# A change to a kernel

A Trainium2 kernel in Tile. Each change is traced through the code before it is run; then its result is given, and at the end why.

## The inputs

From the reference program:

~~~python
D_MODEL = 1024
BATCH = 1
SEQ = 512
DEPTH = 1
GRID_W = 64
CTX_LEN = 256
RMS_EPS = 1e-6
D_MIX = 2 * D_MODEL
HEAD_DIM = 64
SSD_WIDTH = D_MIX // 2
SSD_HEADS = SSD_WIDTH // HEAD_DIM
SSD_GROUPS = 4
SSD_HPG = SSD_HEADS // SSD_GROUPS
SSD_STATE = 128
SSD_CONV = 5
SSD_CHUNK = 128
SSD_CONV_DIM = SSD_WIDTH + 2 * SSD_GROUPS * SSD_STATE
HY_WIDTH = D_MIX - SSD_WIDTH
HY_HEADS = HY_WIDTH // HEAD_DIM
HY_ORDER = 2
HY_SHORT = 3
HY_EMB = 33
HY_BANDS = (HY_EMB - 1) // 2
HY_HIDDEN = 64
HY_TARGET = 1e-2
HY_FAST_DECAY = 0.3
HY_SLOW_DECAY = 1.5
HY_MAX_DECAY = math.log(HY_TARGET) / HY_FAST_DECAY
HY_MIN_DECAY = math.log(HY_TARGET) / HY_SLOW_DECAY
PEER_HEADS = 8
PEER_KEYS = 128
PEER_EXPERTS = PEER_KEYS * PEER_KEYS
PEER_TOPK = 16
PEER_DKEY = 256
PEER_BLOCK = 128
OFF_XBC = SSD_WIDTH
OFF_DT = OFF_XBC + SSD_CONV_DIM
OFF_HY = OFF_DT + 2 * SSD_HEADS
D_IN_PROJ = OFF_HY + (HY_ORDER + 1) * HY_WIDTH
DEPTH_2 = 2
N_EVEN = (DEPTH_2 + 1) // 2
N_ODD = DEPTH_2 // 2
def setup_inputs(seed=0):
    out = dict(first_inputs(seed))
    for name, value in second_inputs(seed + 1).items():
        if name != "x":
            out[name + "_2"] = value
    return out
def setup_inputs(seed=0):
    import zlib
    import numpy as np
    out = dict(_drawn_inputs(seed))
    spreads = {}
    factors = {'ssd_d': 2.803}
    for name, (base, spread) in spreads.items():
        noise = np.random.default_rng([zlib.crc32(name.encode()), seed]).standard_normal(out[name].shape)
        drawn = base * np.exp(spread * noise) if base else spread * noise
        out[name] = jnp.asarray(drawn.astype(out[name].dtype))
    for name, factor in factors.items():
        out[name] = (out[name] * factor).astype(out[name].dtype)
    return out
~~~

## The kernel

This version passes the check below. Parts that the changes do not touch are left out, as marked.

~~~python
# ... lines 1 to 4 stand in the diff
import concourse.tile as tile
from concourse import mybir
F32 = mybir.dt.float32
F32R = mybir.dt.float32r
BF = mybir.dt.bfloat16
I32 = mybir.dt.int32
U32 = mybir.dt.uint32
AF = mybir.ActivationFunctionType
OP = mybir.AluOpType
PSUM = bass.MemoryType.PSUM
DRAM = bass.MemoryType.DRAM
T = 512
TC = 256
D = 1024
STAGGER = 8
HALF = (slice(0, 256), slice(256, 512))
STEPS = 4 * (7 + 32)
NU = 56
def cm(v):
    v = np.asarray(v)
    n = -(-v.size // 128)
    o = np.zeros((n * 128,), v.dtype)
    o[:v.size] = v.ravel()
    return np.ascontiguousarray(o.reshape(n, 128).T)
def wlay(w, g=128, nch=1):
    k, n = w.shape
    kc = k // 128 // nch
    return np.ascontiguousarray(w.reshape(nch, kc, 128, n // g, g).transpose(3, 0, 2, 1, 4)).reshape(n // g * nch, 128, kc * g)
def pad_k(w, k):
    o = np.zeros((k, w.shape[1]), w.dtype)
    o[:w.shape[0]] = w
    return o
class Vecs:
    def __init__(self):
        self.cols, self.at, self.n = [], {}, 0
    def add(self, name, a):
        self.at[name] = (self.n, a.shape[1])
        self.n += a.shape[1]
        self.cols.append(a)
def f32r_round(a):
    b = np.ascontiguousarray(a.astype(np.float32)).view(np.uint32).astype(np.uint64)
    lsb = (b >> 12) & 1
    b = (b + 0x7FF + lsb) & 0xFFFFF000
    return b.astype(np.uint32).view(np.float32)
# ... lines 49 to 64 left out
def prep(inp):
# ... lines 66 to 107 left out
    a['pv'] = i['peer_v'][0].reshape(128, 128, 1024)
# ... lines 109 to 140 left out
    for at, x in parts:
        o[at:at + x.size, 0] = x
    return o
def prep2(a, i, v):
# ... lines 145 to 159 left out
    a['evout'] = wlay(i['ev_w_out_2'][0])
# ... lines 161 to 186 left out
    a['odout'] = wlay(i['od_w_out_2'][0])
# ... lines 188 to 195 left out
    same = (p[:, None] // 64) == (p[None, :] // 64)
# ... lines 197 to 200 left out
class Kern:
    def __init__(self, ctx, tc, ap, at, dbg=None):
        self.tc, self.nc, self.ap, self.at, self.dbg = tc, tc.nc, ap, at, dbg or {}
# ... lines 204 to 221 left out
    def v(self, name, j=None, n=1):
        s, w = self.at[name]
        if j is None:
# ... lines 225 to 244 left out
    def weights(self, src, first, n, f, last=None, l_eng=None):
        fs = f if isinstance(f, list) else [f]
        for i in range(first, first + n, 2):
            m = min(2, first + n - i)
            w = [fs[(i + q) % len(fs)] for q in range(m)]
            raw = self.wp.tile([128, 2, max(fs)], F32, name='wraw', bufs=2)
# ... lines 251 to 254 left out
                    self.nc.sync.dma_start(raw[:, q, 0:w[q]], src[i + q, :, 0:w[q]])
            for q in range(m):
                if last is not None and i + q == first + n - 1:
                    yield self.split(last, raw[:, q, 0:w[q]], 'wx')
                else:
                    yield self.wsplit(raw[:, q, 0:w[q]], l_eng)
    def wsplit(self, raw, l_eng=None):
        self.wn += 1
        if self.we is not None and self.wn % 3 == 0:
            return self.split(self.we, raw, 'we', l_eng=l_eng)
        return self.split(self.wp, raw, 'wd', bufs=2, l_eng=l_eng)
    def dense(self, src, first, n, kt, movs, evac, chunks=None, g=128, head=0, tail=0, last=None, l_eng=None, early=(0, 0)):
        for _ in self.dense_steps(src, first, n, kt, movs, evac, chunks, g, head, tail, last, l_eng, early):
            pass
    def dense_steps(self, src, first, n, kt, movs, evac, chunks=None, g=128, head=0, tail=0, last=None, l_eng=None, early=(0, 0)):
        chunks = chunks or [kt]
        ws = self.weights(src, first * len(chunks), n * len(chunks), [c * g for c in chunks], last, l_eng)
        def by_halves(n, done):
            w = [[next(ws) for _ in chunks] for _ in range(n)]
            (m, xh, xl), = movs
            pss = [self.mmps() for _ in range(n)] if done is None else None
            for half in HALF:
                for i in range(n):
                    ps = pss[i] if pss else self.mmps()
                    k = 0
                    for kc, (h, l) in zip(chunks, w[i]):
                        for q in range(kc):
                            s = slice(q * g, q * g + g)
                            self.mm3(ps[0:g, half], h[:, s], l[:, s], xh(k)[:, half], xl(k)[:, half], k == 0, k == kt - 1)
                            k += 1
                    if done:
                        done(i, ps[:, half], half)
            return pss
        if head:
            for i, ps in enumerate(by_halves(head, None)):
                evac(first + i, [ps])
                yield
        if early[0]:
            (m, xh, xl), = movs
            w = [next(ws) for _ in range(early[0])]
            pss = [self.mmps() for _ in w]
            for ks in (range(early[1]), range(early[1], kt)):
                for i, ((h, l), ps) in enumerate(zip(w, pss)):
# ... lines 298 to 305 stand in the diff
            k = 0
            for kc in chunks:
                h, l = next(ws)
                for (m, xh, xl), ps in zip(mv, pss):
                    for q in range(kc):
                        s = slice(q * g, q * g + g)
                        self.mm3(ps[0:g, 0:m], h[:, s], l[:, s], xh(k + q), xl(k + q), k + q == 0, k + q == kt - 1)
                k += kc
            evac(t, pss)
            yield
        if tail:
            by_halves(tail, lambda i, ps, half: evac(first + n - tail + i, [ps], half))
            yield
    def softplus(self, pool, x, out, tmpname, p, n):
        nc = self.nc
        t = [pool.tile([128, n], F32, name=f'{tmpname}{j}') for j in range(4)]
        ax, e, r, q = (u[:p] for u in t)
        nc.scalar.activation(ax, x, AF.Abs)
        nc.scalar.activation(e, ax, AF.Exp, scale=-1.0)
        nc.vector.tensor_scalar(r, e, 2.0, None, op0=OP.add)
        nc.vector.reciprocal(r, r)
        nc.vector.tensor_mul(e, e, r)
        nc.vector.tensor_mul(r, e, e)
        nc.vector.tensor_scalar(q, r, 2.0 / 15, 2.0 / 13, op0=OP.mult, op1=OP.add)
        for j in (11, 9, 7, 5, 3, 1):
            nc.vector.tensor_mul(q, q, r)
            nc.vector.tensor_scalar(q, q, 2.0 / j, None, op0=OP.add)
        nc.vector.tensor_mul(q, q, e)
        nc.vector.scalar_tensor_tensor(out, x, 0.0, q, op0=OP.max, op1=OP.add)
    def rstd_small(self, pool, ps, n, scale, eps, name):
        nc = self.nc
        v = pool.tile([128, n], F32, name=name + 'v')
        r = pool.tile([128, n], F32, name=name + 'r')
        t = pool.tile([128, n], F32, name=name + 't')
        nc.vector.tensor_scalar(v, ps, scale, eps, op0=OP.mult, op1=OP.add)
        nc.vector.tensor_scalar(r.bitcast(I32), v.bitcast(I32), -0.5, 1597463007.0, op0=OP.mult, op1=OP.add)
        for _ in range(3):
            nc.vector.tensor_mul(t, r, r)
            nc.vector.scalar_tensor_tensor(t, t, -0.5, v, op0=OP.mult, op1=OP.mult)
            nc.vector.scalar_tensor_tensor(r, t, 1.5, r, op0=OP.add, op1=OP.mult)
        return r
    def col_bcast(self, out, col, n):
        for c in range(n):
# ... lines 349 to 362 left out
            raw = self.wp.tile([128, 2, 1024], F32, name='wraw', bufs=2)
# ... lines 364 to 376 left out
    def ssd_rows(self, pool, fl, fc):
        nc = self.nc
        with self.tc.tile_pool(name='sr', bufs=1) as tp:
            raw = self.wp.tile([128, 2, 256], F32, name='wraw', bufs=2)
# ... lines 381 to 404 left out
            for dst, mf, mb in ((cum, self.le, self.ge), (rem, self.gt, self.lt)):
# ... lines 406 to 408 left out
                pv = ps[:, 0:192].rearrange('p (d c h) -> p c d h', d=2, c=6)
                dv = dst.rearrange('p c (d h) -> p c d h', d=2)
                if dst is cum:
                    nc.scalar.copy(dv, pv)
                else:
                    nc.scalar.activation(dv, pv, AF.Exp)
# ... lines 415 to 435 left out
    def conv(self, tp, ps, n, taps, bias, name, bufs=3):
# ... lines 437 to 448 left out
    def ssd_group(self, g, tp, R, more, got, mod):
# ... lines 450 to 459 left out
        def scaled(tab, c, d, name, bufs, eng=nc.gpsimd):
            o = tp.tile([128, 4, 64], F32, name=name, bufs=bufs)
            w = R[tab][:, c, 16 * d + 4 * g:16 * d + 4 * g + 4]
            eng.tensor_mul(o, xT(c), w[:, :, None].to_broadcast([128, 4, 64]))
# ... lines 464 to 466 left out
        for i in range(6):
            for d in range(2):
# ... lines 469 to 477 left out
                pv = ps[:, 0:256].rearrange('p (h d) -> p h d', h=4)
                if prev[d] is None:
                    nc.scalar.copy(new, pv)
                else:
                    dc = R['dec'][:, c, 16 * d + 4 * g:16 * d + 4 * g + 4]
                    nc.gpsimd.tensor_mul(new, prev[d], dc[:, :, None].to_broadcast([128, 4, 64]))
                    nc.vector.tensor_add(new, new, pv)
# ... lines 485 to 494 left out
        pv = ps.rearrange('p (c l) -> p c l', c=4)
        CBu = tp.tile([128, 4, 128], F32, name='CBu')
        CBl = tp.tile([128, 4, 128], F32, name='CBl')
        nc.vector.tensor_mul(CBu, pv, self.le[:, None, :].to_broadcast([128, 4, 128]))
        nc.vector.tensor_mul(CBl, pv, self.ge[:, None, :].to_broadcast([128, 4, 128]))
# ... lines 500 to 557 left out
    def ssd(self, tp, fl, fc, mod):
# ... lines 559 to 562 left out
        def evac(t, pss):
# ... lines 564 to 579 left out
        proj = self.dense_steps(self.ap['win'], 0, 24, 8, lambda t: [ml, mc] if t % 6 < 3 else [ml], evac)
        R = self.ssd_rows(tp, fl, fc)
        for _ in range(4):
# ... lines 583 to 586 left out
    def phase_a(self):
# ... lines 588 to 591 left out
        with tc.tile_pool(name='fl', bufs=1) as flp:
            with tc.tile_pool(name='fc', bufs=1) as fcp:
                self.mod(self.cst)
                with tc.tile_pool(name='xin', bufs=1) as xp, tc.tile_pool(name='hf', bufs=1) as hf:
# ... lines 596 to 600 left out
                    x = xp.tile([128, 8, T], F32, name='x')
                    c = xp.tile([128, 8, TC], F32, name='ctx')
                    sl, sc = Stat(self, xp, x, 1e-6, False), Stat(self, xp, c, 1e-6, False, ('csq', 'cqa', '', ''), n=TC)
                    for i in range(5):
# ... lines 605 to 609 left out
                        for _ in range(2 if i in (2, 3) else 1):
# ... lines 611 to 621 left out
                    for _ in filters:
                        pass
                with tc.tile_pool(name='ss', bufs=1) as ss:
                    self.ssd(ss, fl, fc, mod)
            with tc.tile_pool(name='hy', bufs=1) as hy:
# ... lines 627 to 641 left out
    def dft(self, tp, dst, src, cs):
        for _ in self.dft_steps(tp, dst, src, cs):
            pass
# ... lines 645 to 661 left out
    def long_conv(self, tp, u, K, out):
# ... lines 663 to 665 left out
        for half in range(2):
# ... lines 667 to 672 left out
            pv = ps.rearrange('p (i c) -> p i c', i=2)
            nc.scalar.copy(uh[:, o], pv)
            nc.vector.tensor_sub(ul[:, o], pv, uh[:, o].bitcast(F32))
            yield
        U = tp.tile([128, 2, 2, 512], F32, name='hyU', bufs=2)
# ... lines 678 to 681 left out
        K = K()
        uc, us, kc, ks = U[:, :, 0], U[:, :, 1], K[:, :, 0], K[:, :, 1]
        t2 = [tp.tile([128, 2, 512], F32, name=f'hyp{i}') for i in range(2)]
        nc.vector.tensor_mul(Y[:, :, 0], uc, kc)
        nc.gpsimd.tensor_mul(t2[0], us, ks)
        nc.vector.tensor_mul(Y[:, :, 1], uc, ks)
# ... lines 688 to 692 left out
        V = tp.tile([128, 2, 2, 512], F32, name='hyU', bufs=2)
# ... lines 694 to 741 left out
    def hy_filters(self, tp):
# ... lines 743 to 747 left out
        def transform(n, fh, fo):
            for cs in range(2):
                K = tp.tile([128, 2, 512], F32, name='hyK', bufs=2)
                yield from self.dft_steps(tp, K, lambda lt, cs: (fh[lt][:, cs], fo[lt][:, cs]), cs)
# ... lines 752 to 754 left out
        for n in range(8):
# ... lines 756 to 786 left out
            for _ in last:
                pass
            last = transform(n, fh, fo)
            yield
        for _ in last:
            pass
    def hy_chain(self, tp, s, u, K):
        nc = self.nc
        y = []
        yield from self.long_conv(tp, [u[s, 0, j] for j in range(2)], lambda: K[s, 0], y)
        pv = lambda a: a.rearrange('p (j e) -> p e j', e=2)
        po = lambda a: a.rearrange('p (e j) -> p e j', e=2)
        z = []
        for j in range(2):
            t1 = tp.tile([128, T], F32, name='hyt1', bufs=2)
            nc.vector.scalar_tensor_tensor(pv(t1), pv(u[s, 0, j]), self.v('hfb0', 2 * s + j), po(y[j]), op0=OP.mult, op1=OP.add)
# ... lines 803 to 807 left out
        for _ in range(3):
            yield
        y = []
        yield from self.long_conv(tp, z, lambda: K[s, 1], y)
        pst = self.mmps('sa', 2)
        for j in range(2):
            t1 = tp.tile([128, T], F32, name='hyt1', bufs=2)
            nc.vector.scalar_tensor_tensor(pv(t1), pv(z[j]), self.v('hfb1', 2 * s + j), po(y[j]), op0=OP.mult, op1=OP.add)
# ... lines 816 to 833 left out
    def hyena(self, tp, flp, fl, mod):
# ... lines 835 to 837 left out
        def evac(t, pss):
# ... lines 839 to 845 left out
        proj = self.dense_steps(self.ap['win'], 24, 24, 8, [(T, lambda k: fl[0][:, k], lambda k: fl[1][:, k])], evac, l_eng=nc.gpsimd)
        load_K(0, 0)
        for _ in range(6):
            next(proj)
        chains = [self.hy_chain(tp, s, u, K) for s in range(4)]
        tiles = {**{g: 1 for g in (5, 8, 31, 33, 36, 38)}, **{10 * p + g: 1 for p in (1, 2) for g in (1, 2, 4, 5, 7, 8)}}
        mix = self.mix_ssd(tp, flp)
        for g in range(60):
# ... lines 854 to 861 left out
            for _ in range(tiles.get(g, 0)):
# ... lines 863 to 867 left out
        for _ in mix:
            pass
    def mix_ssd(self, tp, flp):
# ... lines 871 to 880 left out
        def evac(t, pss):
# ... lines 882 to 885 left out
        for _ in self.dense_steps(ap['wout'], 0, 8, 8, [(T, lambda k: oh[:, k], lambda k: ol[:, k])], evac):
            yield
            yield
    def phase_b(self, r, xp):
        nc, tc, ap = self.nc, self.tc, self.ap
        self.WD = self.dram.tile([128, 16, 128, 32], F32, name='WD')
        with self.tc.tile_pool(name='wo', bufs=1) as wo:
# ... lines 893 to 900 left out
            st = Stat(self, wo, r, 1e-6, False, bufs=4)
            def evac(t, pss, s=slice(None)):
                t -= 8
                nc.vector.scalar_tensor_tensor(r[:, t, s], pss[0], self.M[:, 16 + t, 0:1], r[:, t, s], op0=OP.mult, op1=OP.add)
                st.tile(t, s)
            self.dense(ap['wout'], 8, 8, 8, [(T, lambda k: oh[k], lambda k: ol[k])], evac, tail=3)
# ... lines 907 to 909 left out
            f2 = st.halves(xp, gain, self.M[:, 24:32, 0])
        self.peer_select(f2)
        with self.tc.tile_pool(name='pd', bufs=1) as pd:
            st = Stat(self, pd, r, 1e-6, False)
            self.peer_dense(pd, f2, r, st)
            return st.halves(xp, self.v('final_norm'), None, True, 4.0 ** 0.25)
    def peer_select(self, f2):
        nc, tc, ap = self.nc, self.tc, self.ap
        mov = [(T, lambda k: f2[0][:, k], lambda k: f2[1][:, k])]
        self.geD = self.dram.tile([NU, 128, T], F32, name='geD')
        with self.tc.tile_pool(name='pk', bufs=1) as pk:
# ... lines 921 to 925 left out
            V = [pk.tile([128, 16, 16], F32, name=f'tkV{t}') for t in range(4)]
            I = [pk.tile([128, 16, 16], U32, name=f'tkI{t}') for t in range(4)]
            def evac(j, pss):
# ... lines 929 to 941 left out
            self.dense(ap['wq'], 0, 16, 8, mov, evac, head=3, l_eng=nc.gpsimd)
            steps = self.routing(pk, V, I, eT, io)
            for b, ge in self.peer_act(pk, f2, 0, NU):
# ... lines 945 to 947 left out
                for _ in range(-(-STEPS // NU)):
                    next(steps, None)
            for _ in steps:
                pass
            if 'eT' in self.dbg:
                self.out_dbg('eT', eT)
    def routing(self, tp, V, I, eT, io):
        nc = self.nc
        for t in range(4):
            yield from self.topk(tp, V[t], I[t], eT, t, io)
# ... lines 958 to 978 left out
        If = tp.tile([128, 8, 2, 16], F32, name='tkIf', bufs=2)
# ... lines 980 to 1037 left out
    def peer_dense(self, pd, f2, r, st):
# ... lines 1039 to 1043 left out
        for grp in order:
            W = pd.tile([128, 16, J, 32], F32, name='pW', bufs=2)
            nc.sync.dma_start(W, self.WD[:, :, J * grp:J * grp + J, :])
            tail = 3 if grp == order[-1] else 0
# ... lines 1048 to 1061 left out
            for i in range(0, J, 2):
                raw = self.wp.tile([128, 2, 1024], F32, name='wraw', bufs=2)
                nc.sync.dma_start(raw, ap['pv'][J * grp + i:J * grp + i + 2].rearrange('t p f -> p t f'))
# ... lines 1065 to 1070 left out
            early = [self.mmps() for _ in range(3)]
            for d in range(3):
                product(early[d], d, slice(0, T), range(J - 1))
            for n, half, d in [(0, slice(0, T), d) for d in range(8 - tail)] + [(1, h, d) for h in HALF for d in range(8 - tail, 8)]:
                ps = early[d] if d < 3 else self.mmps()[:, half]
# ... lines 1076 to 1080 left out
                if grp == order[-1]:
# ... lines 1082 to 1084 left out
                    st.tile(d, half if n else slice(None))
    def run(self, out):
        with self.tc.tile_pool(name='wp', bufs=1) as self.wp:
            self.phase_a()
            with self.tc.tile_pool(name='xp', bufs=1) as xp:
                self.we = xp
                r = xp.tile([128, 8, T], F32, name='r')
                x = self.phase_b(r, xp)
                self.phase_c(x, r, xp, out)
    def ffn(self, n, l, x, r, norm):
        nc = self.nc
        with self.tc.tile_pool(name='ffn', bufs=1) as fp:
            hid, gate = [], [None]
            def evac(t, pss):
                if t % 2 == 0:
                    gate[0] = fp.tile([128, T], F32, name='fg', bufs=2)
                    nc.scalar.activation(gate[0], pss[0], AF.Silu)
                else:
                    g = gate[0]
                    nc.vector.tensor_mul(g, g, pss[0])
                    hid.append(self.split(fp, g, f'fh{t}'))
            self.dense(self.ap[f'wi{n}{l}'], 0, 44, 8, [(T, lambda k: x[0][:, k], lambda k: x[1][:, k])], evac, head=3)
            st = Stat(self, fp, r, 1e-5, True)
            def evac2(t, pss, s=slice(None)):
                nc.vector.scalar_tensor_tensor(r[:, t, s], pss[0], 0.5, r[:, t, s], op0=OP.mult, op1=OP.add)
                st.tile(t, s)
            self.dense(self.ap[f'wo{n}{l}'], 0, 8, 22, [(T, lambda k: hid[k][0], lambda k: hid[k][1])], evac2, [8, 8, 6], tail=1, last=fp)
            return norm(st)
    def phase_c(self, x, r, xp, out):
        nc = self.nc
        for l in range(2):
            def norm(j):
                last = l == 1 and j == 2
                return lambda st: st.halves(xp, self.v(f'lg{l}{j}'), self.v(f'lb{l}{j}'), True, None if last else 4.0 ** 0.25, out if last else None)
            x = self.ffn(1, l, x, r, norm(0))
            self.out_dbg(f'a{l}', r)
            x = self.even(x, r, norm(1)) if l == 0 else self.odd(x, r, xp, norm(1))
            self.out_dbg(f'b{l}', r)
            x = self.ffn(2, l, x, r, norm(2))
            self.out_dbg(f'c{l}', r)
    def causal_conv(self, tp, ps, taps, bias, name, bufs):
        nc = self.nc
        k = len(taps)
        acc = tp.tile([128, T], F32, name=name, bufs=bufs)
        nc.scalar.activation(acc, ps, AF.Identity, scale=taps[k - 1], bias=bias)
        for d in range(1, k):
            nc.vector.scalar_tensor_tensor(acc[:, d:], ps[:, 0:T - d], taps[k - 1 - d], acc[:, d:], op0=OP.mult, op1=OP.add)
        return acc
    def mix_out(self, w, kt, yh, yl, r, st):
        nc = self.nc
# ... lines 1135 to 1141 stand in the diff
        with self.tc.tile_pool(name='ev', bufs=1) as ev:
            yh, yl = [None] * 8, [None] * 8
            rg = self.rglru(ev, mov, yh, yl)
            next(rg)
            G = self.ml_gates(ev, mov)
            qk, vT, so = [], [], []
            def evac(t, pss):
                ps = pss[0]
                if t < 8:
                    acc = self.causal_conv(ev, ps, [self.v(f'mcw{j}', t) for j in range(4)], self.v('mcb', t), 'mlc', 2)
                    o = ev.tile([128, T], F32, name=f'mlq{t}')
                    nc.scalar.activation(o, acc, AF.Sigmoid)
                    nc.vector.tensor_mul(o, o, acc)
                    qk.append(o)
                elif t < 12:
                    vc = ev.tile([128, T], F32, name='mlc', bufs=2)
                    nc.scalar.copy(vc, ps)
                    pt = self.mmps('sb', 2)
                    for c in range(4):
                        nc.tensor.transpose(pt[:, c * 128:c * 128 + 128], vc[:, c * 128:c * 128 + 128], self.ident)
                    o = ev.tile([128, 4, 128], F32, name=f'mlvT{t}')
                    nc.scalar.copy(o.rearrange('p a b -> p (a b)'), pt)
                    vT.append(o)
                else:
                    o = ev.tile([128, T], F32, name=f'mlo{t}')
                    nc.scalar.activation(o, ps, AF.Sigmoid)
                    so.append(o)
            proj = self.dense_steps(ap['evin'], 0, 16, 8, mov, evac)
            for t in range(12):
                next(proj)
                next(rg, None)
            for _ in rg:
                pass
            for h in (0, 2):
                den = self.mmps('sa', 2)
                hs = [self.ml_head(ev, G, qk[h + i], qk[4 + h + i], vT[h + i], h + i, i, den) for i in range(2)]
                n = [None] * 2
                for c in range(5):
                    for i in range(2):
                        n[i] = next(hs[i])
                next(proj)
                rd = ev.tile([64, T], F32, name='mlrd', bufs=2)
                nc.scalar.activation(rd, den[0:64], AF.Abs)
                nc.vector.tensor_tensor(rd, rd, G['e4'][:, h // 2], op=OP.max)
                nc.vector.reciprocal(rd, rd)
                ts = [self.ml_norm(ev, n[i], rd, h + i, i, so, yh, yl) for i in range(2)]
# ... lines 1188 to 1197 stand in the diff
        wg = tp.tile([128, 2, 4, 128], F32, name='rgw')
        nc.sync.dma_start(wg.rearrange('p a b c -> p (a b c)'), ap['rgw'])
        nl = tp.tile([128, 4], F32, name='rgl')
        sp = tp.tile([128, 4], F32, name='rglp')
        nc.vector.tensor_scalar(nl, self.v('rlam'), -1.0, None, op0=OP.mult)
        self.softplus(tp, nl, sp, 'rgsp', 128, 4)
        nc.vector.tensor_scalar(sp, sp, 4.0, None, op0=OP.mult)
        us, gs = [], []
        def evac(t, pss):
            j = t - 16
            if j < 4:
                us.append(self.causal_conv(tp, pss[0], [self.v(f'rcw{q}', j) for q in range(4)], self.v('rcb', j), f'rgu{j}', 1))
            else:
                g = tp.tile([128, T], F32, name=f'rgg{j - 4}')
                nc.scalar.copy(g, pss[0])
                gs.append(g)
        proj = self.dense_steps(ap['evin'], 16, 8, 8, mov, evac, head=3)
        for _ in range(4):
            next(proj)
        ta = []
        for j in range(4):
            next(proj)
            u = us[j]
            pr = self.mmps('sa', 2)
            nc.tensor.matmul(pr, wg[:, 0, j], u, start=True, stop=True)
            pi = self.mmps('sb', 2)
            nc.tensor.matmul(pi, wg[:, 1, j], u, start=True, stop=True)
            a = tp.tile([128, T], F32, name='rga', bufs=4)
            nc.scalar.activation(a, pr, AF.Sigmoid, bias=self.v('rba', j))
            i = tp.tile([128, T], F32, name='rgi')
            nc.scalar.activation(i, pi, AF.Sigmoid, bias=self.v('rbx', j))
            nc.scalar.activation(a, a, AF.Tanh, scale=sp[:, j:j + 1])
            nc.vector.tensor_mul(u, u, i)
            ta.append(a)
        yield
        root = []
        for j in range(4):
            root.append(tp.tile([128, T], F32, name=f'mln{j}'))
            nc.scalar.activation(root[j], ta[j], AF.Sqrt)
        for g in gs:
            nc.scalar.activation(g, g, AF.Gelu_apprx_tanh)
        for j in range(4):
            q, b = ta[j], root[j]
# ... lines 1241 to 1248 left out
            yh[j] = tp.tile([128, T], F32, name=f'rgg{j}').bitcast(F32R)
            yl[j] = tp.tile([128, T], F32R, name=f'evyL{j}')
            nc.scalar.copy(yh[j], h)
            nc.vector.tensor_sub(yl[j], h, yh[j].bitcast(F32))
            yield
    def ml_gates(self, tp, mov):
        nc, ap = self.nc, self.ap
        raw = self.wp.tile([128, 2, 512], F32, name='wraw', bufs=2)
# ... lines 1257 to 1259 left out
        for k in range(8):
            s = slice(k * 64, k * 64 + 64)
            self.mm3(ps[0:64], h[:, s], l[:, s], mov[0][1](k), mov[0][2](k), k == 0, k == 7)
# ... lines 1263 to 1297 left out
    def ml_head(self, tp, G, q, k, vT, h, i, den):
        nc = self.nc
        mb = tp.tile([128, T], F32, name='mlmb', bufs=2)
        self.row_bcast(mb, G['d'][0], h, 1, 128)
        pn = self.mmps('sb', 2)
        for c in range(4):
# ... lines 1304 to 1306 left out
            w = tp.tile([128, T], F32, name='mlw', bufs=2)
# ... lines 1308 to 1321 left out
        yield n
    def ml_norm(self, tp, n, rd, h, i, so, yh, yl):
        nc = self.nc
        tag = ('sa', 'sb')[i]
        pb = self.mmps(tag, 2)
        nc.tensor.matmul(pb, self.ident[0:64, 32 * i:32 * i + 1].to_broadcast([64, 128]), rd, start=True, stop=True)
        nc.vector.tensor_mul(n, n, pb)
        yield
        pm = self.mmps(tag, 2)
        nc.tensor.matmul(pm, self.ones, n, start=True, stop=True)
        nc.vector.scalar_tensor_tensor(n, pm, -1.0 / 128, n, op0=OP.mult, op1=OP.add)
        sq = tp.tile([128, T], F32, name='mlw', bufs=2)
        nc.scalar.activation(sq, n, AF.Square)
        yield
        pst = self.mmps(tag, 2)
        for c in range(4):
            nc.tensor.matmul(pst[:, c:c + 1], sq[:, c * 128:c * 128 + 128], self.ones[:, 0:1], start=True, stop=True)
        rs = self.rstd_small(tp, pst[:, 0:4], 4, 1.0 / 128, 1e-6, f'mlr{i}')
        yield
        pb = self.mmps(tag, 2)
        self.col_bcast(pb, rs, 4)
        nc.vector.scalar_tensor_tensor(n, n, self.v('mng', h), pb, op0=OP.mult, op1=OP.mult)
        nc.vector.tensor_mul(n, n, so[h])
        yh[4 + h], yl[4 + h] = (tp.tile([128, T], F32, name=f'mlq{h + o}').bitcast(F32R) for o in (0, 4))
        nc.scalar.copy(yh[4 + h], n)
        nc.vector.tensor_sub(yl[4 + h], n, yh[4 + h].bitcast(F32))
    def odd(self, x, r, xp, norm):
        nc, tc, ap = self.nc, self.tc, self.ap
        mov = [(T, lambda k: x[0][:, k], lambda k: x[1][:, k])]
        with tc.tile_pool(name='od', bufs=1) as od:
            y = od.tile([128, 8, T], F32, name='ody')
            c2 = od.tile([128, 1664], F32, name='cst2')
            nc.sync.dma_start(c2, ap['cst2'])
            self.same, self.same_le = c2[:, 0:128], c2[:, 128:256]
            self.lev = [c2[:, 256 + 128 * j:384 + 128 * j] for j in range(7)]
            self.start64 = c2[:, 1152:1664]
            self.swap = od.tile([128, 128], F32, name='swap')
            nc.vector.tensor_copy(self.swap[:, 0:64], self.ident[:, 64:128])
            nc.vector.tensor_copy(self.swap[:, 64:128], self.ident[:, 0:64])
            self.mask2 = od.tile([128, 2, 128], F32, name='mask2')
            nc.vector.tensor_copy(self.mask2[:, 0], self.lt)
            nc.vector.tensor_copy(self.mask2[:, 1], self.le)
            with tc.tile_pool(name='rk', bufs=1) as rk:
# ... lines 1365 to 1373 stand in the diff
        pst = self.mmps()
        for c in range(4):
            nc.tensor.matmul(pst[:, 2 * c:2 * c + 2], sq[:, c * 128:c * 128 + 128], self.gsel, start=True, stop=True)
        if clamp:
            v = tp.tile([128, 8], F32, name=name + 'c')
            nc.vector.tensor_scalar(v, pst[:, 0:8], eps, None, op0=OP.max)
            r = self.rstd_small(tp, v, 8, 1.0, 0.0, name)
        else:
            r = self.rstd_small(tp, pst[:, 0:8], 8, scale, eps, name)
        if meanwhile:
            meanwhile()
        rb = tp.tile([128, 8, 64], F32, name=name + 'b')
        nc.vector.tensor_copy(rb, r[:, :, None].to_broadcast([128, 8, 64]))
        pb = self.mmps()
        for c in range(4):
            nc.tensor.matmul(pb[:, c * 128:c * 128 + 128], rb[:, 2 * c:2 * c + 2].rearrange('p a b -> p (a b)'), self.ident, start=True, stop=True)
        return pb
    def rwkv(self, tp, mov, y):
        nc, ap = self.nc, self.ap
        V = self.v
        lora = y[:, 7]
        nc.sync.dma_start(lora, ap['lora'])
        omu = tp.tile([128, 13], F32, name='omu')
        nc.vector.tensor_scalar(omu, V('rmu'), -1.0, 1.0, op0=OP.mult, op1=OP.add)
        got = {}
        def shift(ps, q, acc):
            nc.scalar.activation(acc, ps, AF.Identity, scale=omu[:, q:q + 1])
            nc.vector.scalar_tensor_tensor(acc[:, 1:], ps[:, 0:T - 1], V('rmu', q), acc[:, 1:], op0=OP.mult, op1=OP.add)
            return acc
        def evac(t, pss):
            if t == 0:
                lo = shift(pss[0], 12, y[:, 6])
                nc.scalar.activation(lo[0:32], lo[0:32], AF.Tanh)
                nc.scalar.activation(lo[64:128], lo[64:128], AF.Sigmoid)
                got['lo'] = lo
            else:
                j, part = divmod(t - 1, 3)
                got[j, part] = shift(pss[0], 4 * part + j, y[:, 4] if (j, part) == (1, 0) else tp.tile([128, T], F32, name='rk' + 'rkv'[part], bufs=(1, 2, 2)[part]))
        proj = self.dense_steps(ap['odin'], 0, 13, 8, mov, evac, head=3)
        next(proj)
        lo = got['lo']
        D = {}
        prep = lambda j: self.rwkv_prep(tp, j, proj, got, lora, lo, y[:, 5], D)
        for _ in prep(0):
            pass
        done, tails = [0, 0], []
        heads = [None, None]
        nxt, step = prep(1), 0
        ws = self.weights(ap['odin'], 13, 4, 1024)
        pv = []
        ahead = [self.gla_values(ws, mov, tag, pv) for tag in ('sa', 'sb')]
        while done[1] < 4:
            for hp in range(2):
                if heads[hp] is None and done[hp] < 4 and (hp == 0 or step >= STAGGER):
                    j = done[hp]
                    if j not in D:
                        for _ in nxt:
                            pass
                    if hp == 0:
                        nxt = prep(j + 1) if j < 3 else self.gla_decays(tp, mov, y)
                        gate = False
                    heads[hp] = self.rwkv_head(tp, hp, *D[j], y[:, j])
                if heads[hp] is not None and next(heads[hp], 0) == 0:
# ... lines 1437 to 1446 left out
            step += 1
            if done[0] == 4:
                next(ahead[0], None)
        for _ in ahead[0]:
            pass
        meanwhile = lambda: [next(ahead[1], None) for _ in range(3)]
        meanwhile()
        for _ in self.rwkv_tail(tp, 3, got[3, 2], lora, lo, tp.tile([128, T], F32, name='rkd'), y[:, 3], meanwhile):
            meanwhile()
        for _ in ahead[1]:
            pass
        return pv
    def rwkv_prep(self, tp, j, proj, got, lora, lo, spare, D):
        nc = self.nc
        kap = math.exp(-0.5)
        V = self.v
        more = (lambda: next(proj)) if j == 0 else (lambda: None)
        for _ in range((3, 0, 2, 2)[j]):
# ... lines 1465 to 1537 left out
        nc.tensor.matmul(pr, self.same, r, start=True, stop=True)
        nc.vector.tensor_mul(v, v, pr)
        D[j] = KR, BK, TM, lks
    def rwkv_tail(self, tp, j, v, lora, lo, spare, yt, meanwhile=None):
        nc, V = self.nc, self.v
        pm = self.mmps()
        nc.tensor.matmul(pm, self.same, yt, start=True, stop=True)
# ... lines 1545 to 1555 left out
    def rwkv_head(self, tp, hp, KR, BK, TM, lks, yt):
# ... lines 1557 to 1619 left out
        py = self.mmps(tag, 2)
        mm(py, self.swap[ra], KR[ra, 1], start=True, stop=True)
# ... lines 1622 to 1641 left out
        G = H[:, 0]
        for c in range(1, 4):
# ... lines 1644 to 1646 left out
            p1 = self.mmps()
            mm(p1[rb, 0:64], Mx[rb, c], G[rb], start=True, stop=True)
            Gn = tp.tile([128, 64], F32, name=f'rkG{hp}', bufs=2)
            nc.vector.scalar_tensor_tensor(Gn[rb], p1[rb, 0:64], lks[rb, c:c + 1], H[rb, c], op0=OP.mult, op1=OP.add)
            G = Gn
            yield
        nc.vector.tensor_copy(yt[ra], py[ra])
    def gla_decays(self, tp, mov, y):
        nc, ap = self.nc, self.ap
        V = self.v
        t = lambda name: tp.tile([128, T], F32, name=name)
        raw = self.wp.tile([128, 2, 512], F32, name='wraw', bufs=2)
        nc.sync.dma_start(raw[:, 0], ap['odgd'][0])
        h, l = self.wsplit(raw[:, 0])
        gB = t('rka')[0:16, 0:256]
        nc.sync.dma_start(gB, ap['glagB'])
        yield
        ps = self.mmps()
        for k in range(8):
            s = slice(k * 64, k * 64 + 64)
            self.mm3(ps[0:64], h[:, s], l[:, s], mov[0][1](k), mov[0][2](k), k == 0, k == 7)
        gd = t('rksg')[0:16]
        nc.scalar.copy(gd, ps[0:16])
        yield
        for j in range(2):
            pz = self.mmps()
            nc.tensor.matmul(pz, gB[:, j * 128:j * 128 + 128], gd, start=True, stop=True)
            z = t('rkr')
            nc.vector.tensor_scalar(z, pz, V('ggb', j), -1.0, op0=OP.add, op1=OP.mult)
            yield
            e = t('rkkk')
            nc.scalar.activation(e, z, AF.Abs)
            nc.scalar.activation(e, e, AF.Exp, scale=-1.0)
            nc.scalar.activation(e, e, AF.Ln, bias=1.0)
            yield True
            nc.vector.scalar_tensor_tensor(z, z, 0.0, e, op0=OP.max, op1=OP.add)
            nc.vector.tensor_tensor_scan(y[:, 5 - j], self.start64, z, 0.0, op0=OP.mult, op1=OP.add)
            yield
    def gla_values(self, ws, mov, tag, out):
        w = [next(ws) for _ in range(2)]
        pss = [self.mmps(tag, 2) for _ in w]
        for k in range(8):
            for (h, l), ps in zip(w, pss):
                s = slice(k * 128, k * 128 + 128)
# ... lines 1691 to 1697 stand in the diff
        bc, dl = [y[:, 5], y[:, 4]], []
        for j in range(2):
            d = tp.tile([128, 8], F32, name=f'gld{j}')
            nc.scalar.activation(d, ch8(bc[j])[:, :, 63], AF.Exp, scale=-1.0 / 16)
            dl.append(d)
        qd, ki, kd, vT, og = [None] * 2, [None] * 2, [None] * 2, [], []
        def tmaj(src, name):
            pt = self.mmps('sb', 2)
            for c in range(4):
                nc.tensor.transpose(pt[:, c * 128:c * 128 + 128], src[:, c * 128:c * 128 + 128], self.ident)
            o = tp.tile([128, 4, 128], F32, name=name)
            nc.scalar.copy(o.rearrange('p a b -> p (a b)'), pt)
            return o
        def evac(t, pss):
            q, ps = t - 17, pss[0]
            if q < 2:
                e = tp.tile([128, T], F32, name=f'glq{q}')
                nc.scalar.activation(e, bc[q], AF.Exp, scale=-1.0 / 16)
                nc.vector.scalar_tensor_tensor(e, ps, 0.125, e, op0=OP.mult, op1=OP.mult)
                qd[q] = e
            elif q < 4:
                j = q - 2
                e = tp.tile([128, T], F32, name=f'glk{j}')
                nc.scalar.activation(e, bc[j], AF.Exp, scale=1.0 / 16)
                nc.vector.tensor_mul(e, e, ps)
                ki[j] = e
                w = tp.tile([128, T], F32, name='glz')
                nc.vector.tensor_sub(ch8(w), ch8(bc[j]), ch8(bc[j])[:, :, 63:64].to_broadcast([128, 8, 64]))
                nc.scalar.activation(w, w, AF.Exp, scale=1.0 / 16)
                nc.vector.tensor_mul(w, w, ps)
                kd[j] = tmaj(w, f'glkd{j}')
            else:
                o = tp.tile([128, T], F32, name=f'glo{q}')
                nc.scalar.activation(o, ps, AF.Silu)
                og.append(o)
        proj = self.dense_steps(ap['odin'], 17, 8, 8, mov, evac)
        next(proj)
        for q, ps in enumerate(pv):
            w = tp.tile([128, T], F32, name='glw', bufs=4)
            nc.scalar.copy(w, ps)
            pv[q] = w
        for q in range(4):
            if q < 3:
                next(proj)
            vT.append(tmaj(pv[q], f'glv{q}'))
        for j in range(4):
            h, l = self.split(tp, y[:, j], f'oy{j}')
            yh.append(h)
            yl.append(l)
# ... lines 1747 to 1770 left out
                    nc.tensor.matmul(ps[:, o], ki[j][rows, o], qd[j][rows, o], start=True, stop=True)
                P[h] = tp.tile([128, 4, 128], F32, name='glP', bufs=4)
                nc.vector.tensor_mul(P[h], ps.rearrange('p (c t) -> p c t', c=4), self.same_le[:, None, :].to_broadcast([128, 4, 128]))
                yield
        s1, s2 = states(), scores()
        for i in range(7):
            next(s1)
            next(s2, None)
            if i in (1, 4):
                next(proj)
        def head(h):
            j, rows = h // 2, slice(64 * (h % 2), 64 * (h % 2) + 64)
            tag = ('sa', 'sb')[h % 2]
            po = self.mmps(tag, 2)
            for c in range(4):
                o = slice(c * 128, c * 128 + 128)
                nc.tensor.matmul(po[:, o], vT[h][:, c], P[h][:, c], start=True, stop=False, skip_group_check=True)
                for q in range(2):
                    n = 2 * c + q
                    if n:
                        s = slice(n * 64, n * 64 + 64)
                        nc.tensor.matmul(po[:, s], St[j][rows, n - 1], qd[j][rows, s], start=False, stop=True, skip_group_check=True)
            yt = y[:, 4 + h]
            nc.scalar.copy(yt, po)
            yield
            pm = self.mmps(tag, 2)
            nc.tensor.matmul(pm, self.ones, yt, start=True, stop=True)
            nc.vector.scalar_tensor_tensor(yt, pm, -1.0 / 128, yt, op0=OP.mult, op1=OP.add)
            sq = tp.tile([128, T], F32, name='glP', bufs=4)
            nc.scalar.activation(sq, yt, AF.Square)
            yield
            pst = self.mmps(tag, 2)
            for c in range(4):
                nc.tensor.matmul(pst[:, c:c + 1], sq[:, c * 128:c * 128 + 128], self.ones[:, 0:1], start=True, stop=True)
            rs = self.rstd_small(tp, pst[:, 0:4], 4, 1.0 / 128, 1e-5, f'glr{h % 2}')
            yield
            pb = self.mmps(tag, 2)
            self.col_bcast(pb, rs, 4)
            nc.vector.scalar_tensor_tensor(yt, yt, V('gng', h), pb, op0=OP.mult, op1=OP.mult)
            nc.vector.tensor_mul(yt, yt, og[h])
            nc.scalar.copy(xh[:, 4 + h], yt)
            nc.vector.tensor_sub(xl[:, 4 + h], yt, xh[:, 4 + h].bitcast(F32))
            yh.append(xh[:, 4 + h])
            yl.append(xl[:, 4 + h])
# ... lines 1815 to 1826 stand in the diff
        self.sqs, self.todo, self.eng = {}, [], eng or K.nc.gpsimd
    def t(self, i, bufs):
        return self.tp.tile([128, self.n], F32, name=self.names[i], bufs=bufs)
    def square(self, k, s):
        nc = self.K.nc
        if k not in self.sqs:
            self.sqs[k] = self.t(0, self.bufs)
        sq = self.sqs[k]
        nc.scalar.activation(sq[:, s], self.r[:, k, s], AF.Square)
        if k == 1:
            self.qa = self.t(1, 2 if self.names[1] == self.names[2] else 1)
            self.eng.tensor_add(self.qa, self.sqs[0], sq)
        elif 1 < k < 7:
            self.eng.tensor_add(self.qa[:, s], self.qa[:, s], sq[:, s])
    def tile(self, k, s=slice(None)):
        K, nc, r = self.K, self.K.nc, self.r
        if not self.mean:
            self.square(k, s)
        else:
            if k == 1:
                self.sa = self.t(2, 2 if self.names[1] == self.names[2] else 1)
                self.eng.tensor_add(self.sa, r[:, 0], r[:, 1])
                pm = K.mmps('sa', 2)
                nc.tensor.matmul(pm, K.ones256, self.sa, start=True, stop=True)
                c = self.t(3, 1 if self.names[3] == 'nmc' else 2)
                nc.scalar.copy(c, pm)
                for j in range(8):
                    nc.vector.tensor_sub(r[:, j], r[:, j], c)
                self.square(0, s)
                self.square(1, s)
            elif k == 2:
                pass
            elif k == 3:
                self.eng.tensor_add(self.sa, r[:, 2], r[:, 3])
            elif 3 < k < 7:
                self.eng.tensor_add(self.sa[:, s], self.sa[:, s], r[:, k, s])
            if k > 1:
                self.square(k, s)
        if k == 7 and s != slice(None):
            self.todo.append(self.scale(s))
    def scale(self, s):
        K, nc, r, tp = self.K, self.K.nc, self.r, self.tp
        t0, t1 = s.start or 0, s.stop or self.n
        nc4, h = (t1 - t0) // 128, f'{t0}_{t1}'
# ... lines 1871 to 1896 left out
    def halves(self, xp, gain, shift, keep=False, alpha=None, out=None):
# ... lines 1898 to 1900 left out
        h, l = (None if out is not None else xp.tile([128, 8, self.n], F32R, name=q) for q in ('xH', 'xL'))
        for s, pb, pm in self.todo:
            F, lag = {}, 1 if keep or self.bufs > 3 else 0
            for i in range(11):
                if i < 8:
                    F[i] = r[:, i, s] if keep else self.t(0, self.bufs)[:, 0:s.stop - s.start]
                    if shift is None:
# ... lines 1908 to 1911 left out
                if shift is not None and 0 <= k < 8:
# ... lines 1913 to 1915 left out
                k = i - (lag if shift is None else 2 * lag)
                if out is not None:
                    if k in (3, 7):
                        nc.sync.dma_start(out.rearrange('p (a b) -> p a b', a=8)[:, k - 3:k + 1, s], r[:, k - 3:k + 1, s])
                elif 0 <= k < 8:
                    nc.scalar.copy(h[:, k, s], F[k])
                    eng = nc.gpsimd if self.mean or k % 2 == 0 else nc.vector
                    eng.tensor_sub(l[:, k, s], F[k], h[:, k, s].bitcast(F32))
        if alpha is not None:
# ... lines 1925 to 1927 left out
def kernel(**inputs):
    import concourse.bacc as bacc
    from concourse.bass_utils import run_bass_kernel_spmd
    arr, at = prep(inputs)
# ... lines 1932 to 1944 left out
~~~

## The check

Each version is built for the chip and then run in the instruction-level simulator with its race detector on. The run must end, and the outputs must be finite and agree with the reference within bounds. A version can fail by a data race, a semaphore race, a deadlock, NaN or inf, wrong values, a read of memory that it has not written, or a refusal by the build. The simulator fills memory that was never written with NaN and refuses most reads of bytes that still belong to an earlier tile. Tile gives a tile its slot at its first write; tiles of one tag take their slots in the order in which the code first writes them, while other ready work may be reordered; a deadlock over slots is found when the kernel is built. The race detector takes semaphore waits and drains, with what follows from them, as order. Queue order serves between TensorE's matmuls and transposes, except in the row-tile case below; on another engine it does not order a compute instruction's write after an earlier compute instruction's read, whatever the distance. It also counts as data races, when nothing orders them, two engines on one PSUM bank and 32-partition quadrant, reads included; two matmuls from different row tiles of one tiling mode into one bank and quadrant; and two Pool instructions in which different Q7 cores both read or both write the same 16 partitions, the cores being counted from each operand's start partition. A wait on an engine's compute instruction covers its earlier compute instructions. Most reads of SBUF or PSUM bytes last written under another tensor's name are refused, padding included.

## Change 1, to the kernel above

~~~diff
--- before.py
+++ after.py
@@ -1,4 +1,5 @@
 import math
+from itertools import islice
 from contextlib import ExitStack
 import numpy as np
 import concourse.bass as bass
@@ -298,8 +299,11 @@
                     for k in ks:
                         s = slice(k * g, k * g + g)
                         self.mm3(ps, h[:, s], l[:, s], xh(k), xl(k), k == 0, k == kt - 1)
+                        if not ks[0]:
+                            yield
                     if ks[0]:
                         evac(first + i, [ps])
+                        yield
         for t in range(first + head + early[0], first + n - tail):
             mv = movs(t) if callable(movs) else movs
             pss = [self.mmps() for _ in mv]
@@ -1135,7 +1139,7 @@
         def evac(t, pss, s=slice(None)):
             nc.vector.tensor_add(r[:, t, s], r[:, t, s], pss[0])
             st.tile(t, s)
-        self.dense(self.ap[w], 0, 8, kt, [(T, lambda k: yh[k], lambda k: yl[k])], evac, tail=3, early=(3, kt // 2))
+        return self.dense_steps(self.ap[w], 0, 8, kt, [(T, lambda k: yh[k], lambda k: yl[k])], evac, tail=3, early=(3, kt // 2))
     def even(self, x, r, norm):
         nc, tc, ap = self.nc, self.tc, self.ap
         mov = [(T, lambda k: x[0][:, k], lambda k: x[1][:, k])]
@@ -1188,10 +1192,16 @@
                 for step in range(4):
                     for t in ts:
                         next(t, None)
+                        for _ in range(2 if h else 0):
+                            next(early, None)
                     if step == 0:
                         next(proj)
-            st = Stat(self, ev, r, 1e-5, True, ('mlw', 'mlmb', 'mlmb', 'mlc'), eng=nc.vector)
-            self.mix_out('evout', 8, yh, yl, r, st)
+                        if not h:
+                            st = Stat(self, ev, r, 1e-5, True, ('mlw', 'mlmb', 'mlmb', 'mlc'), eng=nc.vector)
+                            out = self.mix_out('evout', 8, yh, yl, r, st)
+                            early = islice(out, 12)
+            for _ in out:
+                pass
             return norm(st)
     def rglru(self, tp, mov, yh, yl):
         nc, ap = self.nc, self.ap
@@ -1365,9 +1375,11 @@
                 pv = self.rwkv(rk, mov, y)
             with self.tc.tile_pool(name='gl', bufs=1) as gl:
                 yh, yl = [], []
-                self.gla(gl, mov, y, xp, pv, yh, yl)
                 st = Stat(self, gl, r, 1e-5, True, eng=nc.vector)
-                self.mix_out('odout', 8, yh, yl, r, st)
+                out = self.mix_out('odout', 8, yh, yl, r, st)
+                self.gla(gl, mov, y, xp, pv, yh, yl, out)
+                for _ in out:
+                    pass
                 return norm(st)
     def group_stat(self, tp, sq, n2, scale, eps, name, clamp=False, meanwhile=None):
         nc = self.nc
@@ -1691,7 +1703,7 @@
                 self.mm3(ps, h[:, s], l[:, s], mov[0][1](k), mov[0][2](k), k == 0, k == 7)
             yield
         out += pss
-    def gla(self, tp, mov, y, xp, pv, yh, yl):
+    def gla(self, tp, mov, y, xp, pv, yh, yl, out):
         nc, ap = self.nc, self.ap
         V = self.v
         ch8 = lambda u: u.rearrange('p (c t) -> p c t', c=8)
@@ -1815,12 +1827,15 @@
         for _ in range(2):
             next(proj)
         xh, xl = (xp.tile([128, 8, T], F32R, name=n) for n in ('xH', 'xL'))
+        steps = islice(out, 12)
         for pair in ((0, 1), (2, 3)):
             hs = [head(h) for h in pair]
-            i = 0
             while hs:
-                hs = [h for h in hs if next(h, 0) is None]
-                i += 1
+                for h in hs[:]:
+                    if next(h, 0) == 0:
+                        hs.remove(h)
+                    for _ in range(2 if pair[0] else 1):
+                        next(steps, None)
 class Stat:
     def __init__(self, K, tp, r, eps, mean, names=('nsq', 'nqa', 'nsa', 'nmc'), n=T, bufs=2, eng=None):
         self.K, self.tp, self.r, self.eps, self.mean, self.names, self.n, self.bufs = K, tp, r, eps, mean, names, n, bufs
~~~

### Trace

1. Hunks in diff order.
 - Import: `islice`, host side only.
 - `dense_steps`, early part: a `yield` after each `mm3` of the first k range and one after each early `evac`. It touches the three early weights (`wraw`, `wd`, `we`) and three `mmps()` tiles.
 - `mix_out`: returns the generator instead of draining it.
 - `even`: the `Stat` and the `mix_out` generator are made at h = 0, step 0. At h = 2, two early steps follow each `next(t, None)`, and the rest is drained after the loop.
 - `odd`: the `Stat` and generator are made before `gla`, and the rest is drained after it.
 - `gla` signature: takes `out`.
 - `gla` tail: `steps = islice(out, 12)`, one or two steps after each head step.

2. Yield count. `early=(3, kt // 2)` with kt = 8 gives ks = range(0, 4), then range(4, 8). In the first, `ks[0]` is 0, so each of 3 tiles × 4 k values yields, which makes 12. The 12th next stops at the yield after i = 2, k = 3. `islice(out, 12)` then ends without advancing `out`, so no k ≥ 4 product is traced before the drain. In the second range `ks[0]` is 4, so there is no inner yield and one yield follows each `evac`. The other caller of `dense_steps` with `early` is `dense`, which drains everything and passes the default (0, 0) elsewhere. The counts agree.

3. Are operands k = 0..3 ready in `even`? `for _ in rg: pass` runs before the h loop, and `rglru` sets `yh[j]`, `yl[j]` for j = 0..3 with `nc.scalar.copy` and `tensor_sub`. The lambdas read `yh[k]` late. Closed by those lines.

4. Does `early` exist when used? At h = 0, `range(2 if h else 0)` is empty. At h = 0, step 0 the assignment runs. At h = 2 there are 4 steps × 2 generators × 2 = 16 nexts, and 12 take effect. Python raises nothing here.

5. Position of `proj` against the first early step. `proj = self.dense_steps(ap['evin'], 0, 16, 8, mov, evac)` has no head or tail, so one next gives one tile.
 - `for t in range(12)`: t = 0..11.
 - h = 0: t = 12 before `rd`, and t = 13 at step 0.
 - h = 2: t = 14 before `rd`, and t = 15 at step 0.
 At h = 2, step 0, the loop `for t in ts` with its `next(early, None)` calls stands before `if step == 0: next(proj)`. So four early steps are traced before tile 15 of `proj`.

6. What does the first early step take? `w = [next(ws) for _ in range(early[0])]` makes three splits at once. `wsplit` does `self.wn += 1`. Since `run` sets `self.we = xp`, every third count goes to tag `we`, and the other two to `wd` with `bufs=2`. With counts a, a+1, a+2, exactly one early weight lies in `we` and two in `wd`. Both `wd` slots are held, and `we` holds one weight.
 These weights are read again in the second range, k = 4..7, through the same `w`, so their slots are freed only after those products.

7. What does tile 15 take? `weights` is lazy: `yield self.wsplit(raw[:, q, 0:w[q]], l_eng)` splits weight 15 only at the 16th next, with count a+3. That has the same class modulo 3 as early weight 0. If a+3 is not divisible by three, it needs a `wd` slot, and both belong to early weights. If it is divisible, it needs the `we` slot, which early weight 0 holds. The default `bufs` of `split` is in lines left out; the `we` case rests on it being one, as the pool has `bufs=1`. The `wd` case rests on printed lines alone.

8. Can the early weights be released without tile 15? Their last reads are `mm3` with `yh[k]`, k up to 7. `yh[7]` is written by `ml_norm` with h = 3, after `nc.vector.tensor_mul(n, n, so[h])`. `so[3]` is appended by `evac` at t = 15: `nc.scalar.activation(o, ps, AF.Sigmoid)`. Its `ps` is the product with weight 15. The chain is:
 - split of weight 15 waits for a slot of an early weight;
 - that slot waits for the product with `yh[7]`;
 - `yh[7]` waits for `so[3]`;
 - `so[3]` waits for the product of weight 15.
 This closes on itself. Reordering of ready work does not help, because first writes within a tag follow code order and the early splits stand first in the code.

9. Does `wraw` (`bufs=2`) give a second hold, one that covers the `we` case? The pair (14, 15) of `proj` is loaded at t = 14. Early pair (0, 1) takes the slot of pair (12, 13), already split. Early pair (2, 3) takes the slot of pair (14, 15), whose last reader is the split of weight 15, later in code. So early weight 2 waits for the split of 15, while the split of 15 waits for the slot of an early weight, whose last product again needs `yh[7]`. In the `we` case with two slots there, weight 15 might get through, and this hold would dissolve. That leaves one count class in three open, and only if the hidden default is above one.

10. The old order had no such cycle: `mix_out` was called after both h passes, so all 16 `proj` weights were split, and `yh[4..7]` depended on nothing behind the early weights.

11. `gla`. `proj` there has 8 tiles: 1, then 3 with `if q < 3`, then 2 at i in (1, 4), then 2 more, making 8, all before `steps`. `yh` holds four entries from `for j in range(4)` before the first early step. The heads use only `sa` and `sb`, and they need no new `wd` tile inside the pair loop. `yh.append` keeps order 4, 5, 6, 7: within a pair, head 0 is stepped first. The retirement test `next(h, 0) == 0` matches heads that yield None. No fault is found.

12. PSUM in `even`: three `mmps()` tiles stay open across tile 15, which takes a fourth. The bank count of the default tag is left out. `sa` and `sb` with two each leave four of the eight banks the Trainium skill gives, so a fourth tile is plausible. Interleaving products into distinct tiles does not touch another tile's has-written bits, because two live tiles share no bank.

13. Weighing. The slot cycle of steps 6 to 8 lies on every schedule and is met when slots are assigned at build, before any numeric check. Nothing in `gla` comes ahead of it. The forecast is a deadlock over the `wd`/`we` weight slots, with tile 15 of `proj` in `even` waiting for the early output weights.

Verdict before the run: it deadlocks (chance of passing: 4 in 100).

### Result

The version deadlocked.

~~~text
DeadlockException: Deadlock detected!
Tile wdH_24633 (needed by I-24635, InstTensorCopy from kernel.py::238) is waiting for a slot of tag 'wdH' (without tag= or offset=, a tile's tag is its name) of pool 'wp' (bufs=2); all of that tag's slots are held by wdH_24600, wdH_24604.
Tile wraw_24854 (needed by I-24855, InstDMACopy from kernel.py::253) is waiting for a slot of tag 'wraw' (without tag= or offset=, a tile's tag is its name) of pool 'wp' (bufs=2); all of that tag's slots are held by wraw_24559, wraw_24608.
If the tiles on a line above must be live at the same time, raise bufs= for their tag or give some of them another tag.
  line 1954, in kernel: with tile.TileContext(nc) as tc:
~~~

## Trying a fix

Steps 5 to 8 found this: wdH_24633 is the split for tile 15 of `proj`, and wdH_24600 and wdH_24604 are two early output weights. The `wraw` line is likely the pile-up behind it. A repair must trace tile 15 before the first `next(early, None)`; `gla` already does so.

~~~diff
--- before.py
+++ after.py
@@ -1190,4 +1190,5 @@
                 nc.vector.reciprocal(rd, rd)
                 ts = [self.ml_norm(ev, n[i], rd, h + i, i, so, yh, yl) for i in range(2)]
+                next(proj)
                 for step in range(4):
                     for t in ts:
@@ -1196,5 +1197,4 @@
                             next(early, None)
                     if step == 0:
-                        next(proj)
                         if not h:
                             st = Stat(self, ev, r, 1e-5, True, ('mlw', 'mlmb', 'mlmb', 'mlc'), eng=nc.vector)
~~~

All sixteen `proj` weights are now split before the early weights take their slots, so `so[3]` and `yh[7]` depend on nothing behind those weights. Each pass still takes two tiles of `proj`, and the early steps still run between the norm steps. The three early PSUM tiles are no longer joined by tile 15. What remains is a fault that the deadlock hid, in left-out lines or in `gla`, where the counts agree; a pass is likely. Chance of passing: 88 in 100.

The patched version passed the check.

The pass confirms that tracing tile 15 before the early split removes the deadlock; the patched version was not run on a chip. It cures the fault and keeps all twelve early steps. At both h, `next(proj)` no longer stands between norm steps 0 and 1; h = 0 did not need that. "A repair must trace tile 15" first is too strong: the message also offers more `bufs=` or another tag.

## Why change 1 failed

The deciding rule is Tile's, stated with the check: tiles of one tag are first written in code order, so later ready work cannot take a slot ahead of the early splits. Before the change, `mix_out` was called after both h passes. No output weight was split while a `proj` weight was still to come, and that order protected these lines.

On a chip. The build stops while the instructions are being ordered, so no program exists and nothing reaches a chip.

The trace in hindsight. The trace's forecast was right, and steps 5 to 8 decided it.

Step 9 is false in "Early pair (2, 3) takes the slot of pair (14, 15)". The slot of early pair (0, 1) is free once weights 0 and 1 are split. The message lists two `wraw` holders, likely pairs (14, 15) and (2, 3), so early weight 2 was not held up.

The count class left open in step 7 is settled as likely the `wd` one, since the waiting tile is a `wdH`. Step 7's `we` case and step 12's bank count rested on left-out lines. The patched version traces tile 15 before the early tiles are opened in `even`, so its pass does not settle step 12's doubt for that overlap.

To carry over. When a generator that holds split weights across yields is started early, check that every other weight of the same tag on which its last operand depends is split before it in code order, or that the tag keeps a slot free for that weight while the generator holds its own.
